# A change to a kernel

A Trainium2 kernel in raw Bass. Each change is traced through the code before it is run; then its result is given, and at the end why.

## The inputs

From the reference program:

~~~python
D_MODEL = 1024
BATCH = 1
SEQ = 512
DEPTH = 2
N_META = 16
EXPAND = 2
D_INNER = EXPAND * D_MODEL
N_A = DEPTH // 2
N_B = DEPTH - N_A
GLA_HEADS = 4
GLA_DK_TOTAL = D_INNER // 2
GLA_HEAD_K = GLA_DK_TOTAL // GLA_HEADS
GLA_HEAD_V = D_INNER // GLA_HEADS
GLA_GATE_RANK = 16
GLA_GATE_NORMALIZER = 16.0
GLA_CHUNK = 16
GLA_IN_COLS = 2 * GLA_DK_TOTAL + D_INNER + GLA_GATE_RANK + D_INNER
FOX_HEADS = 16
FOX_HEAD_DIM = D_INNER // FOX_HEADS
FOX_BLOCK = 128
FOX_IN_COLS = 2 * D_INNER
KV_COLS = 2 * D_INNER + FOX_HEADS
RMS_EPS = 1e-6
NEG_INF = -1e30
kernel_name = "gla_fox_yoco_meta_hybrid"
_drawn_inputs = setup_inputs
def setup_inputs(seed: int = 0) -> dict:
    key = jax.random.key(seed)
    ks = jax.random.split(key, 16)
    f32 = jnp.float32
    nrm = lambda k, shape, scale: jax.random.normal(k, shape, f32) * scale
    return {
        "x": nrm(ks[0], (BATCH, SEQ, D_MODEL), 1.0),
        "meta_tokens": nrm(ks[1], (N_META, D_MODEL), 1.0),
        "norm_g": 1.0 + nrm(ks[2], (DEPTH, D_MODEL), 0.02),
        "gla_w_in": nrm(ks[3], (N_A, D_MODEL, GLA_IN_COLS), D_MODEL ** -0.5),
        "gla_w_gate_up": nrm(ks[4], (N_A, GLA_GATE_RANK, GLA_DK_TOTAL), GLA_GATE_RANK ** -0.5),
        "gla_b_gate": nrm(ks[5], (N_A, GLA_DK_TOTAL), 0.02),
        "gla_head_norm_g": 1.0 + nrm(ks[6], (N_A, GLA_HEAD_V), 0.02),
        "gla_w_out": nrm(ks[7], (N_A, D_INNER, D_MODEL), 0.5 * D_INNER ** -0.5),
        "kv_norm_g": 1.0 + nrm(ks[8], (D_MODEL,), 0.02),
        "fox_w_kv": nrm(ks[9], (D_MODEL, KV_COLS), D_MODEL ** -0.5),
        "fox_b_forget": nrm(ks[10], (FOX_HEADS,), 0.02),
        "fox_w_in": nrm(ks[11], (N_B, D_MODEL, FOX_IN_COLS), D_MODEL ** -0.5),
        "fox_w_out": nrm(ks[12], (N_B, D_INNER, D_MODEL), 0.5 * D_INNER ** -0.5),
        "final_norm_g": 1.0 + nrm(ks[13], (D_MODEL,), 0.02),
    }
def setup_inputs(seed=0):
    import zlib
    import numpy as np
    out = dict(_drawn_inputs(seed))
    spreads = {}
    factors = {'norm_g': 4.274,
     'gla_b_gate': 8.0,
     'gla_head_norm_g': 8.0,
     'kv_norm_g': 8.0,
     'fox_b_forget': 8.0,
     'final_norm_g': 2.746}
    for name, (base, spread) in spreads.items():
        noise = np.random.default_rng([zlib.crc32(name.encode()), seed]).standard_normal(out[name].shape)
        drawn = base * np.exp(spread * noise) if base else spread * noise
        out[name] = __import__('jax').numpy.asarray(drawn.astype(out[name].dtype))
    for name, factor in factors.items():
        out[name] = (out[name] * factor).astype(out[name].dtype)
    return out
~~~

## The kernel

This version passes the check below. Parts that the changes do not touch are left out, as marked.

~~~python
import concourse.bass as bass
from concourse import mybir
from contextlib import ExitStack
F32 = mybir.dt.float32
F32R = mybir.dt.float32r
I32 = mybir.dt.int32
ALU = mybir.AluOpType
ACT = mybir.ActivationFunctionType
AX = mybir.AxisListType
P = 128
D_MODEL = 1024
D_INNER = 2 * D_MODEL
META = 16
SEQ = 512
T = META + SEQ
# ... lines 16 to 20 left out
CH = 1024
GLA_HEADS = 4
GLA_DK, GLA_DV = D_INNER // 2 // GLA_HEADS, D_INNER // GLA_HEADS
CT, VT = GLA_DK // P, GLA_DV // P
# ... lines 25 to 27 left out
FOX_HEADS = 16
FOX_Q_SCALE = (D_INNER // FOX_HEADS) ** -0.5
YT = D_INNER // P
EPS = 1e-6
LO_RING, HI_RING = 6, 4
# ... lines 33 to 35 left out
C_ONES = C_HEAD + FOX_HEADS
# ... lines 37 to 62 left out
S0, NS = 2, 12
# ... lines 64 to 72 left out
def strassen(h):
    return S0 <= h < NS
def fox_group(h):
    return (h + 1) // VH if h + 1 < FOX_HEADS and (h + 1) % VH == 0 else None
def fox_step(h):
    group = fox_group(h)
    jobs = [] if strassen(h) else [f"r{h}"]
    if h + 1 == FOX_HEADS:
        return jobs + [f"a{h}"]
    jobs += [f"k{h + 1}"]
    ends = [] if group is None else [f"m{group}"]
    jobs += [f"a{h}"] + ends if strassen(h + 1) else ends + [f"q{h + 1}", f"a{h}"]
    return jobs + ([] if group is None else [f"u{group}"])
def fox_chunks(h):
    group = fox_group(h)
    chunks = [] if strassen(h) else [f"r{h}"]
    if h + 1 < FOX_HEADS:
        chunks += [f"k{h + 1}"]
        chunks += [f"r{h + 1}", f"q{h + 1}", f"e{h + 1}"] if strassen(h + 1) else [f"q{h + 1}"]
    return chunks + ([] if group is None else [f"u{group}{c}" for c in range(VH)])
JOBS = (["LOW"] + [j for h in range(GLA_HEADS) for j in gla_jobs(h)] + [f"W{d}" for d in range(KT)]
        + ["LOWF", "m0", "k0", "u0", "q0"] + [j for h in range(FOX_HEADS) for j in fox_step(h)] + [f"w{d}" for d in range(KT)])
# ... lines 95 to 98 left out
for _job in JOBS:
# ... lines 100 to 121 left out
    _area = PLACE[_job] if _area is None else _area
    BEFORE[_job] = _last.get(_area)
    _last[_area] = _job
CHUNKS = ([c for h in range(GLA_HEADS) for c in gla_strips(h)] + [f"W{d}{half}" for d in range(KT) for half in "ab"]
          + ["k0", "u00", "u01", "u02", "u03", "q0"] + [x for h in range(FOX_HEADS) for x in fox_chunks(h)]
          + [f"w{d}{half}" for d in range(KT) for half in "ab"])
CHUNK = {c: n for n, c in enumerate(CHUNKS)}
LOADED = [c for c in CHUNKS if c[0] != "e"]
AT = {c: n for n, c in enumerate(LOADED)}
LOADS = [sum(CHUNKS[m][0] != "e" for m in range(n % LO_RING, n + 1, LO_RING)) for n in range(len(CHUNKS))]
PRODUCTS = (1, 5, 2, 6, 7, 4, 3)
def made(h, product):
    return len(PRODUCTS) * (h - S0) + PRODUCTS.index(product) + 1
OUTPUTS = ("11", "n5", "m", "22", "21", "12")
def output(h, name):
    return len(OUTPUTS) * (h - S0) + OUTPUTS.index(name) + 1
# ... lines 138 to 141 left out
def program(nc, xT, consts, vecs, w_low, w_up, w_all, w_f, out, rows_out):
    with ExitStack() as c:
# ... lines 144 to 157 left out
        with ExitStack() as one:
            y = sb("y", [P, YT, T], F32, one)
            raw = sb("raw", [P, LO_RING, CH], F32, one)
        y_lo = sb("y_lo", [P, YT, T], F32R)
        w_lo = sb("w_lo", [P, LO_RING, CH], F32R)
        w_hi = sb("w_hi", [P, HI_RING, CH], F32R)
# ... lines 164 to 173 left out
        with ExitStack() as one:
# ... lines 175 to 180 left out
            s2 = sb("s2", [P, CT, T], F32, one)
# ... lines 182 to 202 left out
        with ExitStack() as one:
# ... lines 204 to 206 left out
            with ExitStack() as two_:
# ... lines 208 to 211 left out
                with ExitStack() as three:
# ... lines 213 to 218 left out
                    cum_t = sb("cum_t", [P, NBLK, FOX_HEADS], F32, three)
# ... lines 220 to 227 left out
                    s1_hi = sb("s1_hi", [P, CH // 2], F32R, three)
                    with ExitStack() as four:
                        s1_raw = sb("s1_raw", [P, CH // 2], F32, four)
                    s1_lo = sb("s1_lo", [P, CH // 2], F32R, three)
                    sb("f_rest", [P, 2 * KT * T - 2 * SEQ - 2 * T - VH * P - SUB_ALL - NBLK * FOX_HEADS - 2 * AF_ALL - PR_W[1] - 3 * NBLK - CH], F32, three)
# ... lines 233 to 241 left out
        fb, f_a, f_t, f_u = (y[0:FOX_HEADS, i, :] for i in (15, 14, 13, 12))
# ... lines 243 to 285 left out
        sums = nc.dram_tensor("sums", (FOX_HEADS, T), F32, kind="Internal").ap()
        h_loaded = [sem(f"h_loaded{k}") for k in range(KT)]
        w_loaded = [sem(f"w_loaded{n}") for n in range(LO_RING)]
# ... lines 289 to 307 left out
        t_made, thi_made, tlo_made, sum_made, s1hi_made, s1lo_made, prod_done = (
            sem(n) for n in ("t_made", "thi_made", "tlo_made", "sum_made", "s1hi_made", "s1lo_made", "prod_done"))
# ... lines 310 to 329 left out
        def wait_slot(pe, job):
            b = BEFORE[job]
            if b is None:
# ... lines 333 to 370 left out
        def wait_chunk_used(eng, n):
            name = CHUNKS[n]
            if name[0] == "u":
                g, part = int(name[1]), int(name[2])
                if part < VH - 1:
                    eng.wait_ge(u_used, (VH - 1) * g + part + 1)
                else:
                    eng.wait_ge(job_done, JOB[f"u{g}"] + 1)
            elif name[0] in "rqe" and strassen(int(name[1:])):
                eng.wait_ge(prod_done, made(int(name[1:]), {"r": 2, "e": 3, "q": 4}[name[0]]))
            elif name[0] not in "Ww":
                eng.wait_ge(job_done, JOB[name] + 1)
            elif name[2] == "b":
                eng.wait_ge(job_done, JOB[name[0:2]] + 1)
            else:
                eng.wait_ge(half_done, int(name[1]) + 1 + (KT if name[0] == "w" else 0))
# ... lines 387 to 390 left out
        def _(sp):
            def load(n):
                if n >= LO_RING:
                    wait_chunk_used(sp, n - LO_RING)
                sp.dma_start(raw[:, n % LO_RING, :], w_all[AT[CHUNKS[n]]]).then_inc(w_loaded[n % LO_RING], 16)
            for k in range(KT):
                sp.dma_start(hT[:, k, :], xT[:, k, :]).then_inc(h_loaded[k], 16)
                if k == 0:
                    sp.dma_start(raw[:, 0, 0:CH // 2], w_all[0, :, 0:CH // 2]).then_inc(first_loaded, 16)
                if k == 2:
                    sp.dma_start(raw[:, 0, CH // 2:CH], w_all[0, :, CH // 2:CH]).then_inc(w_loaded[0], 16)
# ... lines 402 to 415 left out
                    sp.wait_ge(biased, NBLK * h)
                else:
                    sp.wait_ge(f_cum, 1)
                    sp.dma_start(sums, fb).then_inc(sums_kept, 16)
                    sp.wait_ge(sums_kept, 16)
                for b in range(NBLK):
                    n = KEYS[b]
                    sp.dma_start(sub[:, SUB_AT[b]:SUB_AT[b] + n], sums[h:h + 1, 0:n].to_broadcast([P, n])).then_inc(sub_loaded[b], 16)
            spread = {CHUNK["u01"] + LO_RING: 0}
            spread.update({CHUNK[f"k{h}"] + LO_RING: h for h in range(1, FOX_HEADS)})
            spill = {CHUNK["r1"] + LO_RING: 0}
            spill.update({CHUNK[f"q{h + 1}"] + LO_RING: h for h in range(1, NS - 1)})
            back = {CHUNK[f"e{NS - 1}"] + LO_RING + 1 + h // 2: h for h in range(0, NS - 1, 2)}
            keep = {CHUNK[f"W{d + 1}b"] + LO_RING: d for d in range(1, KT - 1)}
            keep.update({CHUNK["W1b"] + LO_RING: 0, CHUNK["k0"] + LO_RING: KT - 1})
            for n in range(4, len(CHUNKS)):
                if n in spread:
                    spread_sums(spread[n])
                if n in keep:
                    d = keep[n]
                    sp.wait_ge(h_made, d + 1)
                    sp.dma_start(h_keep[:, d, :], hT[:, d, META:T]).then_inc(h_kept, 16)
                if n == CHUNK["w0b"] + LO_RING:
                    done(sp, f"a{FOX_HEADS - 1}")
                    for d in range(KT):
                        sp.dma_start(hT[:, d, META:T], h_keep[:, d, :]).then_inc(h_loaded[d], 16)
                if n in spill:
                    h = spill[n]
                    sp.wait_ge(fy_made, h + 1)
                    sp.dma_start(y_keep[h], fsr(h)).then_inc(y_kept, 16)
                if n in back:
                    sp.wait_ge(prod_done, made(NS - 1, PRODUCTS[-1]))
                    sp.wait_ge(y_kept, 16 * (NS - 1))
                    for h in range(back[n], min(back[n] + 2, NS - 1)):
                        sp.dma_start(y[:, h, 0:SEQ], y_keep[h]).then_inc(y_back, 16)
                if CHUNKS[n][0] != "e":
                    load(n)
            for d in range(0, KT, 2):
                sp.wait_ge(final_made, d // 2 + 1)
                sp.dma_start(out[:, d:d + 2, :], hT[:, d:d + 2, META:META + HS]).then_inc(stored, 16)
            for b in range(2):
                sp.wait_ge(row_dve, b + 1)
                sp.dma_start(rows_out[b * BLK:(b + 1) * BLK, BANK:2 * BANK], t_rows[b][1]).then_inc(stored, 16)
            sp.wait_ge(stored, 16 * (KT // 2 + 2))
            sp.wait_ge(stored_act, 16 * 2)
        @block.gpsimd
        def _(pool):
            nc.gpsimd.memset(y_lo[0:R_ALL, 12:15, :].bitcast(F32), 0.0).then_inc(g_stack_zeroed, 1)
            pool.wait_ge(cst_loaded, 16)
            def mask_sums(h):
                for b in range(NBLK):
# ... lines 467 to 497 stand in the diff
            def split(n):
                if n >= len(CHUNKS):
                    return
                name = CHUNKS[n]
                if name[0] == "e":
                    act.wait_ge(sum_made, 4 * (int(name[1:]) - S0 + 1))
                else:
                    act.wait_ge(w_loaded[n % LO_RING], 16 * LOADS[n])
                    if name[0] == "q" and strassen(int(name[1:])):
                        act.wait_ge(sum_made, 4 * (int(name[1:]) - S0) + 2)
                if n >= HI_RING:
                    wait_chunk_used(act, n - HI_RING)
                nc.scalar.activation(w_hi[:, n % HI_RING, :], raw[:, n % LO_RING, :], ACT.Copy).then_inc(hi_made, 1)
            def ahead(name):
                split(CHUNK[name] + AHEAD)
            hi_next = [CHUNK[f"W{KT - 1}b"] + AHEAD + 1]
            def split_to(name):
                while hi_next[0] <= CHUNK[name]:
                    split(hi_next[0])
                    hi_next[0] += 1
            def root(name, n_values):
                n = ROOTS.index(name)
                act.wait_ge(sums_done, n + 1)
                if n:
                    act.wait_ge(rstd_made, n)
                nc.scalar.activation(two(sq[:, 0, :]), halves(4), ACT.Sqrt, scale=1.0 / n_values, bias=eps).then_inc(rooted, 1)
            act.dma_start(vec[:], vecs).then_inc(vec_loaded, 16)
            act.dma_start(low_raw[:], w_low).then_inc(low_loaded, 16)
            act.dma_start(up, w_up.rearrange("r (a n) -> (r a) n", n=P)).then_inc(up_loaded, 16)
            act.wait_ge(zeroed, 2)
            nc.scalar.activation(rtok[:, 0:1], eps, ACT.Sqrt)
            act.wait_ge(vec_loaded, 16)
            for k in range(KT):
                act.wait_ge(h_loaded[k], 16)
                nc.scalar.activation(xh[:, k, :], hT[:, k, :], ACT.Copy, scale=vec[:, G_NORM0 + k:G_NORM0 + k + 1]).then_inc(xh_made, 1)
                if k == 0:
                    act.wait_ge(first_loaded, 16)
                    nc.scalar.activation(w_hi[:, 0, 0:CH // 2], raw[:, 0, 0:CH // 2], ACT.Copy).then_inc(first_hi, 1)
                if k == 2:
                    act.wait_ge(w_loaded[0], 16)
                    nc.scalar.activation(w_hi[:, 0, CH // 2:CH], raw[:, 0, CH // 2:CH], ACT.Copy).then_inc(hi_made, 1)
            act.wait_ge(up_loaded, 16)
            nc.scalar.activation(up_h, up, ACT.Copy).then_inc(up_hi, 1)
            split(1)
            split(2)
            for k in range(KT):
                if k >= 2:
                    act.wait_ge(added, max(1, k - 2))
                nc.scalar.activation(sq[:, k % 2, :], hT[:, k, :], ACT.Square).then_inc(squared, 1)
            done(act, "LOW")
            def glow_group(n):
# ... lines 549 to 566 left out
            def gate_abs(h, t):
# ... lines 568 to 571 left out
                nc.scalar.activation(s1[:, t, :], s2[:, t, :], ACT.Abs, bias=vec[:, col:col + 1]).then_inc(g_abs, 1)
# ... lines 573 to 584 left out
            def decays(h):
# ... lines 586 to 591 left out
                v = s2[:, :, 0:SEQ].rearrange("p t (a h n) -> p t a h n", h=2, n=32)
# ... lines 593 to 603 left out
                nc.scalar.activation(kb[:], s2[:, :, 0:SEQ], ACT.Exp, scale=-1 / GATE_NORM).then_inc(exp_made, 1)
# ... lines 605 to 732 left out
            H = FOX_HEADS
# ... lines 734 to 744 left out
            def summed_queries_hi(h):
                act.wait_ge(out_made, output(h, "21"))
                act.wait_ge(score_done, GLA_HEADS + NBLK * h)
                nc.scalar.activation(fq_hi[:], fkf[:, 0:SEQ], ACT.Copy).then_inc(qhi_made, 1)
            def keep_first(h):
                act.wait_ge(prod_done, made(h, 1))
                if h > S0:
                    act.wait_ge(out_made, output(h - 1, "12"))
                nc.scalar.activation(first, bank(0, 0, HS), ACT.Copy).then_inc(copied, 1)
            def sum_hi_first(h):
                act.wait_ge(sum_made, 4 * (h - S0) + 1)
                if h > S0:
                    act.wait_ge(prod_done, made(h - 1, 5))
                nc.scalar.activation(s1_hi[:], s1_raw[:], ACT.Copy).then_inc(s1hi_made, 1)
# ... lines 759 to 786 left out
            def fox_gate(h):
                if strassen(h):
# ... lines 789 to 802 left out
                nc.scalar.activation(a_hi[:, 512:928], bank(5, 0, 416), ACT.Copy).then_inc(ahi_made, 1)
                if h == 0:
                    act.wait_ge(stack_zeroed, 4)
                nc.scalar.activation(a_hi[R_LO:R_ALL, 1376:1408], bank(5, 416, 448, 0, META), ACT.Copy)
                nc.scalar.activation(a_hi[R_HI:META, 1376:1408], bank(5, 416, 448, 0, META), ACT.Copy).then_inc(ahi_made, 1)
                nc.scalar.activation(a_hi[:, 928:1376], bank(6, 0, 448), ACT.Copy).then_inc(ahi_made, 1)
            def z_high(n0, n1):
                for i in range(n0, n1):
                    act.wait_ge(fy_made, i + 1)
                    if i == 0:
                        act.wait_ge(y_back, 16 * (NS - 1))
                    nc.scalar.activation(z_hi[:, i, :], y[:, i, 0:SEQ], ACT.Copy).then_inc(zhi_made, 1)
            done(act, "LOWF")
            x = slot("LOWF")
            for r, part in ((32, f_a), (64, f_t), (96, f_u)):
                nc.scalar.activation(two(part), psum[r:r + H, x * BANK:(x + 2) * BANK].rearrange("p (h n) -> p h n", h=2)[:, :, 0:HALF],
                                     ACT.Copy).then_inc(f_copied, 1)
            end_groups_out(0)
            split_to("u02")
            act.wait_ge(x2_normed, 1)
            nc.scalar.activation(x2h[:, 0:4, :], x2n[:, 0:4, :], ACT.Copy).then_inc(x2h_made, 1)
            act.wait_ge(f_logit, 1)
            nc.scalar.activation(f_t, fb, ACT.Abs, bias=vec[0:H, B_F:B_F + 1]).then_inc(f_act, 1)
            act.wait_ge(f_act, 1)
            nc.scalar.activation(f_t, f_t, ACT.Exp, scale=-1.0).then_inc(f_act, 1)
            keys_hi(0)
            act.wait_ge(f_act, 2)
            nc.scalar.activation(f_t, f_t, ACT.Ln, bias=1.0).then_inc(f_act, 1)
            act.wait_ge(x2_normed, 2)
            nc.scalar.activation(x2h[:, 4:8, :], x2n[:, 4:8, :], ACT.Copy).then_inc(x2h_made, 1)
            split_to("u03")
            end_values_hi(0)
            split_to("q0")
            split_to("r0")
            split_to("k1")
            fox_values_hi(0)
            queries_hi(0)
            for h in range(H):
                g = fox_group(h)
                if h + 1 < H and strassen(h + 1):
                    n = h + 1
                    split_to(f"r{n}")
                    if n == S0 or fox_group(h - 1) is not None:
                        sum_hi_first(n)
                    split_to(f"q{n}")
                    softmax(h)
                    fox_gate(h)
                    split_to(f"e{n}")
                    keep_first(n)
                    keys_hi(n)
                    if g is None:
# ... lines 854 to 863 stand in the diff
                        end_groups_out(g)
                        split_to(f"u{g}2")
                        end_values_hi(g)
                        split_to(f"u{g}3")
                        split_to(f"k{n + 1}")
                        split_to(f"r{n + 1}")
                        fox_values_hi(g)
                    continue
                if strassen(h):
                    split_to(f"q{h + 1}")
                else:
                    split_to(CHUNKS[CHUNK[f"r{h}"] + AHEAD])
                if h + 1 == H:
                    z_high(8, 11)
                softmax(h)
                if g is not None:
                    split_to(f"u{g}0")
                elif h + 1 < H:
                    split_to(CHUNKS[CHUNK[f"k{h + 1}"] + AHEAD])
                else:
                    z_high(11, 12)
                fox_gate(h)
                if h + 1 < H:
                    keys_hi(h + 1)
                else:
                    split_to(CHUNKS[CHUNK["w0a"] + AHEAD])
                probs_hi(h)
                if h == 0:
                    for n in range(4):
                        act.wait_ge(t_made, 4)
                        nc.scalar.activation(t_hi[:, n], t_raw[:, n], ACT.Copy).then_inc(thi_made, 1)
                if h + 1 == H:
                    z_high(12, H - 1)
                if h == H - 2:
                    done(act, f"k{H - 1}")
                    z_high(0, 4)
                if h + 1 < H:
                    if g is not None:
                        split_to(f"u{g}1")
                        end_groups_out(g)
                    else:
                        split_to(CHUNKS[CHUNK[f"q{h + 1}"] + AHEAD])
                    queries_hi(h + 1)
                if g is not None:
                    split_to(f"u{g}2")
                    split_to(f"u{g}3")
                    end_values_hi(g)
                    split_to(f"r{h + 1}")
                    split_to(f"k{h + 2}")
                    fox_values_hi(g)
                    split_to(f"q{h + 2}")
# ... lines 915 to 951 left out
        def _(dve):
            def split(n):
# ... lines 954 to 957 left out
                if name[0] == "r" and strassen(int(name[1:])):
                    dve.wait_ge(sum_made, 4 * (int(name[1:]) - S0 + 1))
                nc.vector.tensor_tensor(w_lo[:, n % LO_RING, :], raw[:, n % LO_RING, :], w_hi[:, n % HI_RING, :].bitcast(F32),
                                        ALU.subtract).then_inc(lo_made, 1)
            def ahead(name):
                split(CHUNK[name] + AHEAD)
            lo_next = [CHUNK["u00"]]
            def split_to(name):
                while lo_next[0] <= CHUNK[name]:
                    split(lo_next[0])
                    lo_next[0] += 1
            def tt(out, a, b, op, made):
                nc.vector.tensor_tensor(out, a, b, op).then_inc(made, 1)
# ... lines 971 to 979 left out
            for k in range(KT):
# ... lines 981 to 983 left out
                if k == 0:
                    dve.wait_ge(first_hi, 1)
                    tt(w_lo[:, 0, 0:CH // 2], raw[:, 0, 0:CH // 2], w_hi[:, 0, 0:CH // 2].bitcast(F32), ALU.subtract, first_lo)
                if k == 2:
                    dve.wait_ge(hi_made, 1)
                    tt(w_lo[:, 0, CH // 2:CH], raw[:, 0, CH // 2:CH], w_hi[:, 0, CH // 2:CH].bitcast(F32), ALU.subtract, lo_made)
# ... lines 990 to 993 left out
            for k in range(1, KT):
                dve.wait_ge(squared, k + 1)
                if k == 1:
                    tt(acc[:], sq[:, 0, :], sq[:, 1, :], ALU.add, added)
                else:
                    dve.wait_ge(added, k - 1)
                    tt(acc[:], acc[:], sq[:, k % 2, :], ALU.add, added)
            dve.wait_ge(glow_copied, 1)
            tt(two(glow), halves(slot("LOW"), RANK), two(glow_groups[0]), ALU.add, glow_summed)
# ... lines 1003 to 1010 left out
            for n in (1, 2):
                dve.wait_ge(glow_copied, n + 1)
                dve.wait_ge(glow_summed, n)
                tt(glow, glow, glow_groups[n], ALU.add, glow_summed)
            split(3)
            dve.wait_ge(rstd_made, 1)
            def gate_read(h, t):
# ... lines 1018 to 1020 left out
                tt(two(s2[:, t, :]), halves(slot(f"G{h}{t}")), two(rstd[:]), ALU.mult, g_read)
            def gate_min(h, t):
                dve.wait_ge(g_abs, 2 * h + t + 1)
                col = B_GATE + h * CT + t
                nc.vector.tensor_scalar(s2[:, t, :], s2[:, t, :], vec[:, col:col + 1], 0.0, ALU.add, ALU.min).then_inc(g_min, 1)
            def gate_sums(h):
                dve.wait_ge(g_ln, h + 1)
                dve.wait_ge(g_min, 2 * h + 2)
                tt(s2[:], s2[:], s1[:], ALU.subtract, g_log)
                dve.wait_ge(g_log, h + 1)
                for t in range(CT):
                    nc.vector.tensor_tensor_scan(b_[:, t, :], reset, s2[:, t, :], 0.0, ALU.mult, ALU.add).then_inc(g_cum, 1)
# ... lines 1033 to 1038 left out
            def decays(h):
# ... lines 1040 to 1043 left out
                minus_at(s2, 64, 31)
# ... lines 1045 to 1051 left out
                minus_at(s2, 128, 127)
# ... lines 1053 to 1128 left out
            def gla_out(h, v):
# ... lines 1130 to 1134 left out
                if v == 1:
                    dve.wait_ge(sums_done, h + 1)
                    tt(acc[:], sq[:, 0, :], sq[:, 1, :], ALU.add, hacc_made)
                elif v > 1:
                    dve.wait_ge(hacc_made, 3 * h + v - 1)
                    tt(acc[:], acc[:], sq[:, v % 2, :], ALU.add, hacc_made)
# ... lines 1141 to 1228 left out
            head_norm(3)
            y_low(3)
            ahead("W0b")
            dve.wait_ge(f_loaded, 16)
            tt(f_w[:], f_raw[:], vec[:, G_KV:G_KV + KT].rearrange("p (k n) -> p k n", n=1).to_broadcast([P, KT, RANK]), ALU.mult, f_w_made)
            for d in range(KT):
                if 0 < d < KT - 1:
                    ahead(f"W{d}a")
                done(dve, f"W{d}")
                tt(two(hT[:, d, :]), halves(slot(f"W{d}")), two(hT[:, d, :]), ALU.add, h_made)
                dve.wait_ge(sq_made, d + 1)
                if d == 1:
                    dve.wait_ge(sums_done, 5)
                    tt(acc[:], sq[:, 0, :], sq[:, 1, :], ALU.add, acc_made)
                elif d > 1:
                    dve.wait_ge(acc_made, d - 1)
                    tt(acc[:], acc[:], sq[:, d % 2, :], ALU.add, acc_made)
                dve.wait_ge(zh_made, d + 1)
                dve.wait_ge(h_made, d + 1)
                nc.vector.scalar_tensor_tensor(zl[:, d, :], hT[:, d, :], vec[:, G_KV + d:G_KV + d + 1], zh[:, d, :].bitcast(F32),
                                               op0=ALU.mult, op1=ALU.subtract).then_inc(zl_made, 1)
                if 0 < d < KT - 1:
                    ahead(f"W{d}b")
            dve.wait_ge(h_made, KT)
            dve.wait_ge(f_w_made, 1)
            tt(z_end[:], hT[:, :, SEQ:T], vec[:, G_KV:G_KV + KT].rearrange("p (k n) -> p k n", n=1).to_broadcast([P, KT, META]), ALU.mult, z_end_made)
            H = FOX_HEADS
            U_ORDER = (3, 2, 0, 1)
            nc.vector.memset(fv_end[0:R_ALL, :].bitcast(F32), 0.0).then_inc(stack_zeroed, 1)
            nc.vector.memset(a_hi[0:R_ALL, AF_AT[NBLK]:AF_ALL].bitcast(F32), 0.0).then_inc(stack_zeroed, 1)
            done(dve, "m0")
            split_to("u00")
            inverse("x2", rstd[:])
            def fox_key(h):
                done(dve, f"k{h}")
                if h:
                    dve.wait_ge(khi_made, h)
                    dve.wait_ge(klo_made, h)
                    if strassen(h - 1):
                        dve.wait_ge(qhi_made, h)
                        dve.wait_ge(qlo_made, h)
                nc.vector.scalar_tensor_tensor(two(fkf[:]), halves(slot(f"k{h}")), -FOX_Q_SCALE if strassen(h) else FOX_Q_SCALE, two(rstd[:]),
                                               op0=ALU.mult, op1=ALU.mult).then_inc(kf_made, 1)
            def keys_lo(h):
                dve.wait_ge(khi_made, h + 1)
                dve.wait_ge(kf_made, h + 1)
                tt(fk_lo[:], fkf[:], fk_hi[:].bitcast(F32), ALU.subtract, klo_made)
            def queries_lo(h):
                dve.wait_ge(qhi_made, h + 1)
                tt(fq_lo[:], bank(slot(f"q{h}")), fq_hi[:].bitcast(F32), ALU.subtract, qlo_made)
            def summed_queries_lo(h):
# ... lines 1280 to 1285 stand in the diff
                dve.wait_ge(y_kept, 16 * (h - 1))
                two_first = first.rearrange("p (a n) -> p a n", a=1).to_broadcast([P, 2, HS])
                tt(two(fsr(h)), two(bank(7)), two_first, ALU.add, out_made)
                dve.wait_ge(out_made, output(h, "11"))
                tt(first, bank(1, 0, HS), fsr(h)[:, HS:SEQ], ALU.add, out_made)
            def second_sums(h):
                dve.wait_ge(prod_done, made(h, 7))
                dve.wait_ge(khi_made, h + 1)
                dve.wait_ge(klo_made, h + 1)
                tt(fkf[:, 0:HS], bank(0, HS, SEQ), fsr(h)[:, HS:SEQ], ALU.add, out_made)
                dve.wait_ge(out_made, output(h, "n5"))
                tt(fkf[:, HS:SEQ], bank(0, HS, SEQ), first, ALU.add, out_made)
                dve.wait_ge(prod_done, made(h, 4))
                dve.wait_ge(out_made, output(h, "m"))
                tt(fkf[:, 0:HS], bank(2, 0, HS), fkf[:, 0:HS], ALU.add, out_made)
            def last_sum_of(h):
                dve.wait_ge(prod_done, made(h, 3))
                dve.wait_ge(out_made, output(h, "m"))
                tt(fsr(h)[:, HS:SEQ], bank(0, 0, HS), first, ALU.add, out_made)
            def sum_lo_first(h):
                dve.wait_ge(s1hi_made, h - S0 + 1)
                dve.wait_ge(sum_made, 4 * (h - S0) + 3)
                tt(s1_lo[:], s1_raw[:], s1_hi[:].bitcast(F32), ALU.subtract, s1lo_made)
            def end_values_sum(g):
                parts = end_groups(g)
                dve.wait_ge(end_copied, 3 * g + 1)
                tt(parts[0], bank(slot(f"m{g}"), 0, VH * P, 0, META), parts[1], ALU.add, end_sum)
                for n in (2, 3):
                    dve.wait_ge(end_copied, 3 * g + n)
                    dve.wait_ge(end_sum, 3 * g + n - 1)
                    tt(parts[0], parts[0], parts[n], ALU.add, end_sum)
            def end_values_lo(g):
                dve.wait_ge(end_hi, 2 * g + 2)
                nc.vector.scalar_tensor_tensor(fv_end[R_LO:R_ALL, :], end_groups(g)[0], rtok[0:META, NBLK:NBLK + 1], fv_end[0:META, :].bitcast(F32),
                                               op0=ALU.mult, op1=ALU.subtract).then_inc(end_lo, 1)
            def fox_values_lo(g):
                for n, b in enumerate(U_ORDER):
                    dve.wait_ge(fvhi_made, NBLK * g + n + 1)
                    nc.vector.scalar_tensor_tensor(fv_lo[:, b, :], bank(4 + b), rtok[:, b:b + 1], fv_hi[:, b, :].bitcast(F32),
                                                   op0=ALU.mult, op1=ALU.subtract).then_inc(fvlo_made, 1)
            def scores(b):
                return (bank(7, 272, 416), bank(7, 0, 272), bank(6, 0, 400), halves(4))[b]
            def subtract_sums(h, b):
                n = KEYS[b]
                dve.wait_ge(score_done, GLA_HEADS + NBLK * h + max(b, 1) + 1)
                dve.wait_ge(sub_made, NBLK * h + b + 1)
                if h:
                    dve.wait_ge(prob_done, h)
                o, off = pr[b][:, 0:n], sub[:, SUB_AT[b]:SUB_AT[b] + n]
                if b == NBLK - 1:
                    o, off = two(o), two(off)
                nc.vector.scalar_tensor_tensor(o, off, cum_t[:, b, h:h + 1], scores(b), op0=ALU.subtract, op1=ALU.subtract).then_inc(biased, 1)
# ... lines 1338 to 1389 left out
            tt(two(fb), halves(x, H), two(f_a), ALU.add, f_sum)
            for n, part in enumerate((f_t, f_u)):
                dve.wait_ge(f_copied, n + 2)
                dve.wait_ge(f_sum, n + 1)
                tt(fb, fb, part, ALU.add, f_sum)
# ... lines 1395 to 1400 left out
            nc.vector.tensor_scalar(fb, fb, vec[0:H, B_F:B_F + 1], 0.0, ALU.add, ALU.min).then_inc(f_min, 1)
# ... lines 1402 to 1409 left out
            nc.vector.tensor_tensor_scan(fb, ones[0:H, 0:1].to_broadcast([H, T]), f_t, 0.0, ALU.mult, ALU.add).then_inc(f_cum, 1)
            x = slot("m0") + 1
            dve.wait_ge(rtok_done, 1)
            nc.vector.tensor_copy(rtok[:, 0:NBLK], bank(x, ROOT_AT, ROOT_AT + NBLK * 32).rearrange("p (b n) -> p b n", n=32)[:, :, 0]).then_inc(rtok_made, 1)
            nc.vector.tensor_copy(rtok[0:META, NBLK:NBLK + 1], bank(x, ROOT_AT + 128, ROOT_AT + 129, 0, META)).then_inc(rtok_made, 1)
            split_to("u02")
            norm_lo(0)
            end_values_sum(0)
            dve.wait_ge(cum_done, 1)
            nc.vector.tensor_copy(cum_t[:].rearrange("p b h -> p (b h)"), bank(x, CUM_AT, CUM_AT + NBLK * H)).then_inc(cum_made, 1)
            split_to("u03")
            norm_lo(1)
            dve.wait_ge(rtok_made, 4)
            end_values_lo(0)
            split_to("q0")
            split_to("r0")
            fox_values_lo(0)
            queries_lo(0)
            def token_sums():
                x11, x12, x21, x22 = quarter(x2n, 0, 0), quarter(x2n, 0, 1), quarter(x2n, 1, 0), quarter(x2n, 1, 1)
                dve.wait_ge(sums_kept, 16)
                dve.wait_ge(end_lo, 1)
                tt(t_raw[:, 0], x11, x12, ALU.subtract, t_made)
                dve.wait_ge(t_made, 1)
                nc.vector.scalar_tensor_tensor(t_raw[:, 1], t_raw[:, 0], -1.0, x22, op0=ALU.mult, op1=ALU.subtract).then_inc(t_made, 1)
                tt(t_raw[:, 2], x22, x12, ALU.subtract, t_made)
                dve.wait_ge(t_made, 2)
                nc.vector.scalar_tensor_tensor(t_raw[:, 3], t_raw[:, 1], -1.0, x21, op0=ALU.mult, op1=ALU.subtract).then_inc(t_made, 1)
            for h in range(H):
                g = fox_group(h)
                if h + 1 < H and strassen(h + 1):
                    n = h + 1
                    if h >= S0:
                        last_sum_of(h)
                        split_to(f"r{n}")
                    maxima(h)
                    split_to(f"r{n}")
                    sum_lo_first(n)
                    if h + 1 == S0:
                        for i in range(4):
                            dve.wait_ge(thi_made, i + 1)
                            tt(t_lo[:, i], t_raw[:, i], t_hi[:, i].bitcast(F32), ALU.subtract, tlo_made)
                    scale_probs(h)
                    fox_key(n)
                    split_to(f"q{n}")
                    keys_lo(n)
                    split_to(f"e{n}")
                    probs_lo(h)
                    first_sums(n)
                    second_sums(n)
                    if g is None:
# ... lines 1461 to 1466 stand in the diff
                        done(dve, f"m{g}")
                        split_to(f"u{g}0")
                        end_values_sum(g)
                        split_to(f"u{g}1")
# ... lines 1471 to 1476 stand in the diff
                if strassen(h):
                    last_sum_of(h)
                maxima(h)
                if strassen(h):
                    split_to(f"q{h + 1}")
                elif h + 1 < H:
                    split_to(CHUNKS[CHUNK[f"r{h}"] + AHEAD])
                scale_probs(h)
                if h + 1 == H:
                    z_low(8, 11)
                if h + 1 < H:
                    if g is None:
                        split_to(CHUNKS[CHUNK[f"k{h + 1}"] + AHEAD])
                    fox_key(h + 1)
                    keys_lo(h + 1)
                else:
                    split_to(CHUNKS[CHUNK[f"r{h}"] + AHEAD])
                    z_low(11, 12)
                    split_to(CHUNKS[CHUNK["w0a"] + AHEAD])
                probs_lo(h)
                if h == 0:
                    token_sums()
                if h + 1 == H:
                    z_low(12, H - 1)
                if h == H - 2:
                    z_low(0, 4)
                elif g is not None:
                    done(dve, f"m{g}")
                    split_to(f"u{g}1")
                elif S0 < h + 1 < H:
                    split_to(CHUNKS[CHUNK[f"q{h + 1}"] + AHEAD])
# ... lines 1508 to 1513 stand in the diff
                    split_to(f"u{g}2")
                    end_values_sum(g)
                    split_to(f"u{g}3")
                    end_values_lo(g)
                    split_to(f"r{h + 1}")
                    split_to(f"k{h + 2}")
                    fox_values_lo(g)
                    split_to(f"q{h + 2}")
                if h == H - 2:
                    z_low(4, 8)
            z_low(H - 1, H)
            ahead("w0b")
            for d in range(KT - 1):
                if d:
                    ahead(f"w{d}a")
                done(dve, f"w{d}")
                dve.wait_ge(h_loaded[d], 32)
                tt(hT[:, d, META:T], bank(slot(f"w{d}")), hT[:, d, META:T], ALU.add, o_made)
                dve.wait_ge(sq_made, KT + d + 1)
                if d == 1:
                    tt(acc[:, 0:SEQ], sq[:, 0, 0:SEQ], sq[:, 1, 0:SEQ], ALU.add, acc_made)
                elif d > 1:
                    dve.wait_ge(acc_made, KT - 1 + d - 1)
                    tt(acc[:, 0:SEQ], acc[:, 0:SEQ], sq[:, d % 2, 0:SEQ], ALU.add, acc_made)
                if d:
                    ahead(f"w{d}b")
            d = KT - 1
            ahead(f"w{d}a")
            ahead(f"w{d}b")
            dve.wait_ge(h_loaded[d], 32)
            def last_add(half):
                if half:
                    done(dve, f"w{d}")
                else:
                    dve.wait_ge(tail_done, 1)
                cols = slice(META + half * HS, META + half * HS + HS)
                tt(hT[:, d, cols], bank(slot(f"w{d}") + half, 0, HS), hT[:, d, cols], ALU.add, o_made)
            def last_roots(half):
                dve.wait_ge(tail_rooted, half + 1)
                nc.vector.reciprocal(t_inv[:, 2 * half:2 * half + 2], t_root[:, 2 * half:2 * half + 2]).then_inc(tail_root, 1)
                dve.wait_ge(tail_root, half + 1)
            def last_scale(d0):
                dve.wait_ge(tail_spread, 1)
                dve.wait_ge(scaled, KT)
                roots = bank(SPREAD, 0, HS).rearrange("p (a n) -> p a n", a=1).to_broadcast([P, 2, HS])
                tt(hT[:, d0:d0 + 2, META:META + HS], hT[:, d0:d0 + 2, META:META + HS], roots, ALU.mult, final_made)
            last_add(0)
            dve.wait_ge(sq_made, KT + KT)
            dve.wait_ge(acc_made, KT - 1 + d - 1)
            tt(acc[:, 0:HS], acc[:, 0:HS], sq[:, d % 2, 0:HS], ALU.add, acc_made)
            last_roots(0)
# ... lines 1565 to 1579 left out
        def _(pe):
            def weights(name):
                n = CHUNK[name]
                pe.wait_ge(lo_made, n + 1)
                return w_hi[:, n % HI_RING, :].rearrange("p (k n) -> p k n", n=P), w_lo[:, n % LO_RING, :].rearrange("p (k n) -> p k n", n=P)
            def project(parts, w, x, ktiles, first, last, before=None):
                for k in ktiles:
                    if before is not None:
# ... lines 1588 to 1802 left out
            def end_values(g):
# ... lines 1804 to 1806 left out
                for k in range(KT):
                    if k % 2 == 0:
                        n = CHUNK[f"u{g}{k // 2}"]
                        pe.wait_ge(w_loaded[n % LO_RING], 16 * LOADS[n])
                    r = 32 * (k % 4)
                    w = raw[:, CHUNK[f"u{g}{k // 2}"] % LO_RING, :].rearrange("p (k n) -> p k n", k=2)
# ... lines 1813 to 1816 left out
            def sums_by_token():
                pe.wait_ge(f_cum, 1)
                pe.wait_ge(rtok_made, 4)
                for b in range(NBLK):
                    i = nc.tensor.transpose(bank(slot("m0") + 1, CUM_AT + FOX_HEADS * b, CUM_AT + FOX_HEADS * (b + 1)),
                                            fb[:, META + BLK * b:META + BLK * (b + 1)], ident[0:FOX_HEADS, 0:FOX_HEADS])
                i.then_inc(cum_done, 1)
            def fox_values(g):
# ... lines 1825 to 1829 left out
                for part in range(VH):
                    n = CHUNK[f"u{g}{part}"]
                    pe.wait_ge(lo_made, n + 1)
                    w = [m.rearrange("p (k n) -> p k n", k=2) for m in (w_hi[:, n % HI_RING, :], w_lo[:, n % LO_RING, :])]
# ... lines 1834 to 1900 left out
            H = FOX_HEADS
# ... lines 1902 to 1910 left out
            def product(o, w, k0, x):
# ... lines 1912 to 1914 left out
                i.then_inc(prod_done, 1)
# ... lines 1916 to 1920 left out
            def first_products(h):
                i = h - S0
# ... lines 1923 to 1935 left out
            def middle_products(h):
                product(bank(7, HS, SEQ), weights(f"e{h}"), 0, mt2)
                w = weights(f"q{h}")
                pe.wait_ge(copied, h - S0 + 1)
# ... lines 1940 to 1945 left out
            for h in range(H):
                n = 4 if h % VH == 0 else 0 if strassen(h) else 2
# ... lines 1948 to 1950 left out
                if strassen(h):
# ... lines 1952 to 1967 left out
                last = fox_group(h) is not None
                if h + 1 < H and strassen(h + 1):
# ... lines 1970 to 1974 left out
                    if last:
                        end_values(fox_group(h))
                    last_product(h + 1)
                    if last:
                        fox_values(fox_group(h))
                    continue
                if strassen(h):
# ... lines 1982 to 2039 left out
def kernel(x, meta_tokens, norm_g, gla_w_in, gla_w_gate_up, gla_b_gate, gla_head_norm_g, gla_w_out, kv_norm_g,
# ... lines 2041 to 2057 left out
    for name in LOADED:
        n = int("".join(x for x in name if x.isdigit()))
        if name[0] in "Ww":
            half_rows = name[-1] == "b"
            chunks.append(rows(wo1 if name[0] == "W" else wo2, CH * half_rows, KT, n * P, P))
# ... lines 2063 to 2077 left out
    vec[0:FOX_HEADS, B_F] = arr(fox_b_forget)
# ... lines 2079 to 2085 left out
    for h in range(FOX_HEADS):
# ... lines 2087 to 2089 left out
    ins = {
# ... lines 2091 to 2096 left out
        "w_f": strip(wkv, 2 * D_INNER, FOX_HEADS).reshape(P, KT, RANK),
# ... lines 2098 to 2107 left out
~~~

## The check

Each version is built for the chip and then run in the instruction-level simulator with its race detector on. The run must end, and the outputs must be finite and agree with the reference within bounds. A version can fail by a data race, a semaphore race, a deadlock, NaN or inf, wrong values, a read of memory that it has not written, or a refusal by the build. The simulator fills memory that was never written with NaN and refuses most reads of bytes that still belong to an earlier tile.

## Change 1, to the kernel above

~~~diff
--- before.py
+++ after.py
@@ -467,31 +467,9 @@
                     pool.wait_ge(sub_loaded[b], 16 * (h + 1))
                     diag = sub[:, SUB_AT[b] + KEYS[b] - BLK:SUB_AT[b] + KEYS[b]]
                     nc.gpsimd.tensor_tensor(diag, diag, above, ALU.add).then_inc(sub_made, 1)
-            def weight_sums(h):
-                i = h - S0
-                r, q, e = (CHUNK[f"{x}{h}"] for x in "rqe")
-                w11, w12 = raw[:, r % LO_RING, 0:CH // 2], raw[:, r % LO_RING, CH // 2:CH]
-                w21, w22 = raw[:, q % LO_RING, 0:CH // 2], raw[:, q % LO_RING, CH // 2:CH]
-                s2, s4 = raw[:, e % LO_RING, 0:CH // 2], raw[:, e % LO_RING, CH // 2:CH]
-                for n in (r, q):
-                    pool.wait_ge(w_loaded[n % LO_RING], 16 * LOADS[n])
-                if i:
-                    pool.wait_ge(prod_done, made(h - 1, 5))
-                nc.gpsimd.tensor_tensor(s1_raw[:], w21, w22, ALU.add).then_inc(sum_made, 1)
-                pool.wait_ge(sum_made, 4 * i + 1)
-                nc.gpsimd.tensor_tensor(w21, w21, w11, ALU.add).then_inc(sum_made, 1)
-                wait_chunk_used(pool, e - LO_RING)
-                nc.gpsimd.tensor_tensor(s2, s1_raw[:], w11, ALU.add).then_inc(sum_made, 1)
-                pool.wait_ge(sum_made, 4 * i + 3)
-                nc.gpsimd.tensor_tensor(s4, s2, w12, ALU.add).then_inc(sum_made, 1)
             mask_sums(0)
             for h in range(FOX_HEADS):
-                late = fox_group(h) is not None
-                if late and h + 1 < FOX_HEADS:
-                    mask_sums(h + 1)
-                if strassen(h + 2):
-                    weight_sums(h + 2)
-                if not late and h + 1 < FOX_HEADS:
+                if h + 1 < FOX_HEADS:
                     mask_sums(h + 1)
         @block.scalar
         def _(act):
@@ -854,10 +832,10 @@
                         split_to(f"k{n + 1}")
                     probs_hi(h)
                     if g is None:
+                        summed_queries_hi(n)
                         if strassen(n + 1):
                             split_to(f"r{n + 1}")
                             sum_hi_first(n + 1)
-                        summed_queries_hi(n)
                     else:
                         split_to(f"u{g}1")
                         summed_queries_hi(n)
@@ -1280,6 +1258,23 @@
                 dve.wait_ge(qhi_made, h + 1)
                 dve.wait_ge(out_made, output(h, "21"))
                 tt(fq_lo[:], fkf[:, 0:SEQ], fq_hi[:].bitcast(F32), ALU.subtract, qlo_made)
+            def weight_sums(h):
+                i = h - S0
+                r, q, e = (CHUNK[f"{x}{h}"] for x in "rqe")
+                w11, w12 = raw[:, r % LO_RING, 0:CH // 2], raw[:, r % LO_RING, CH // 2:CH]
+                w21, w22 = raw[:, q % LO_RING, 0:CH // 2], raw[:, q % LO_RING, CH // 2:CH]
+                s2, s4 = raw[:, e % LO_RING, 0:CH // 2], raw[:, e % LO_RING, CH // 2:CH]
+                for n in (r, q):
+                    dve.wait_ge(w_loaded[n % LO_RING], 16 * LOADS[n])
+                if i:
+                    dve.wait_ge(prod_done, made(h - 1, 5))
+                nc.vector.tensor_tensor(s1_raw[:], w21, w22, ALU.add).then_inc(sum_made, 1)
+                dve.wait_ge(sum_made, 4 * i + 1)
+                nc.vector.tensor_tensor(w21, w21, w11, ALU.add).then_inc(sum_made, 1)
+                wait_chunk_used(dve, e - LO_RING)
+                nc.vector.tensor_tensor(s2, s1_raw[:], w11, ALU.add).then_inc(sum_made, 1)
+                dve.wait_ge(sum_made, 4 * i + 3)
+                nc.vector.tensor_tensor(s4, s2, w12, ALU.add).then_inc(sum_made, 1)
             def first_sums(h):
                 dve.wait_ge(prod_done, made(h, 6))
                 dve.wait_ge(copied, h - S0 + 1)
@@ -1461,6 +1456,8 @@
                         split_to(f"k{n + 1}")
                         summed_queries_lo(n)
                         fox_out(h)
+                        if strassen(h + 2):
+                            weight_sums(h + 2)
                     else:
                         summed_queries_lo(n)
                         fox_out(h)
@@ -1471,6 +1468,7 @@
                         end_values_lo(g)
                         split_to(f"u{g}2")
                         split_to(f"u{g}3")
+                        weight_sums(h + 2)
                         split_to(f"k{n + 1}")
                         fox_values_lo(g)
                     continue
@@ -1508,6 +1506,8 @@
                 if h + 1 < H:
                     queries_lo(h + 1)
                 fox_out(h)
+                if h == 0:
+                    weight_sums(S0)
                 if h == H - 2:
                     split_to(CHUNKS[CHUNK[f"q{h + 1}"] + AHEAD])
                 if g is not None:
~~~

### Trace

1. Hunks in the diff's order.
 - Pool: `weight_sums` goes (writers of `s1_raw`, `raw` slots q and e, increments of `sum_made`). `mask_sums(h + 1)` now runs for each h.
 - ACT, `g is None`: `summed_queries_hi(n)` moves ahead of `split_to(f"r{n + 1}")` and `sum_hi_first(n + 1)`.
 - DVE: the same `weight_sums` body, on `nc.vector`.
 - DVE calls: after `fox_out(h)` when g is None; after `split_to(f"u{g}3")` when g is set; `weight_sums(S0)` at h = 0.

2. Coverage. With VH = 4 (four `u` parts), `fox_group` is set at h = 3, 7, 11. `strassen` holds for 2..11. Calls: h=0→2, h=1→3, h=2→4, h=3→5, then on to h=9→11. At h=10, `strassen(12)` is false. h=11 does not enter the branch, since `strassen(12)` is false. Each of 2..11 is summed once and in order, so `sum_made` targets 4i+1..4i+4 stay right.

3. Chunk numbers, with r0 = B: k1=B+1, q1=+2, r1=+3, k2=+4, r2=+5, q2=+6, e2=+7, k3=+8, r3=+9, q3=+10, e3=+11, k4=+12, r4=+13, q4=+14, e4=+15, u10..u13=+16..19, k5=+20, r5=+21, q5=+22, e5=+23.

4. Does DVE block itself? Its `split` of an r chunk waits `sum_made >= 4 * (h - S0 + 1)`, now its own increment, so the sums must come first in program order. AHEAD: DVE's last `ahead("W6b")` must end at k0, as `lo_next` starts at u00; k0 is W6b+3, so AHEAD = 3. At h=0 the furthest DVE split is k1+3 = B+4 = k2, short of r2. At h=1 it goes to k3 (B+8) before `weight_sums(3)`, short of r3. At h=3 it goes to u13 (B+19), then `weight_sums(5)`, then k5; r5 comes at h=4. Each r split follows its sums.

5. First trip, h=0. `weight_sums(2)` waits for r2 and q2. SP's load of r2 needs B-1 = q0 used, and q2 needs B = r0 used. Jobs q0 and r0 precede a0 in `JOBS`, and the call follows `fox_out(0)`. Spread 1 sits at k1+6 = B+7 and spill 0 at B+9, both beyond q2. `wait_chunk_used(e2 - 6)` is k1, already waited for by `fox_key(1)`. No later DVE work is needed.

6. h=1. `weight_sums(3)` needs load B+9 (r1 used, spill 0: `fy_made >= 1`) and B+10 (k2 used, spread 2: `biased >= 8`, given by `maxima(1)`, which runs earlier). `made(2, 5)` = 2 and r2 used = `made(2, 2)` = 3 are both below what `second_sums(2)` has waited for, `made(2, 4)` = 6. h=2: r4 needs e2 used (`made(2, 3)` = 7), q4 needs k3 done, k4's spill needs `fy_made >= 2`, and spread 3 at B+14 needs `biased >= 12`. All are earlier work.

7. Group trip, h=3, is the tightest. `weight_sums(5)` waits for r5 (B+21), whose load needs e4 used: `made(4, 3)`, from PE's `last_product(4)`. Its inputs come from `split_to("e4")` and `second_sums(4)`, all issued before. q5 needs u10 used, and e5-6 = B+17 = u11 needs `u_used >= 5`; both come from PE's `fox_values(1)`. PE waits there for `lo_made` of each part, and DVE's `split_to("u13")` stands before the sums. `fox_out(3)` is before them too, so SP's spill 3 at B+20 (`fy_made >= 4`) is met. Is PE held by `fox_values_lo(1)`, placed after the sums? It only drains the result of that job. Waits inside left-out `fox_values` lines are not visible; the printed ones close. h=7 has the same layout: e9-6 = u21, `u_used >= 8`.

8. ACT order. `sum_hi_first(n + 1)` waits `sum_made`, now produced by DVE after `summed_queries_lo(n)`, which waits `qhi_made >= n's count` from ACT. In the old order that would be a cycle; in the new one `summed_queries_hi(n)` is issued first. For h=1, `sum_made >= 5` then depends on `fox_out(1)`, whose ACT inputs (`softmax`, `fox_gate`, `probs_hi`) precede. In the g branch ACT issues `split_to("r5")`, which waits for the load and u11's use but for no sum. `split_to("q5")` at h=4 waits for `sum_made >= 14`, issued at DVE's h=3.

9. Memory. `raw` leaves its stack before `w_lo` is allocated, and `s1_raw` leaves before `s1_lo`, so the low parts appear to overlay them. Could a DVE low write spoil a sum input? Split r waits for all four sums. Split q follows `hi_made`, which follows 4i+2, but it only writes slot q; does `s4 = s2 + w12` read slot q? No, it reads the e and r slots, and anyway q's split is issued an iteration later. Overwriting `s1_raw` needs `made(h-1, 5)`: by then PE has used `s1_hi` and `s1_lo`, whose makers read `s1_raw`. `s1_lo`'s DVE write is behind that same wait. The e slot is written after the old chunk's use is waited for.

10. Reads after writes on DVE. The Trainium skill's VectorE page warns that its DRAIN does not make a same-engine read-after-write safe without a semaphore. `w21 += w11` and `s2` follow a wait for 4i+1, and `s4` follows 4i+3. In-order increments from a strict FIFO engine make 4i+3 cover `s2`. Later DVE readers: split q follows `hi_made`, which follows 4i+2, split e follows `hi_made` after 4(i+1), and `sum_lo_first` waits 4i+3.

11. Operands: fp32 SBUF, P partitions from 0, legal for VectorE. `s2` is local and hides the outer `s2` only in the body. `wait_chunk_used` and `made` are visible at program level.

12. Pool. `mask_sums(h+1)` waits `sub_loaded >= 16 * (h + 2)`. SP reloads `sub` only after `biased`, and DVE's biasing waits `sub_made`. Nothing in those waits used the removed sums.

13. Weighing. No cycle or unordered access appears. The riskiest new access is DVE's write of s2/s4 of e5 into u11's slot at h=3, closed by `wait_chunk_used(dve, e - LO_RING)` with `split_to(f"u{g}3")` ahead of it. The residue is in the left-out PE lines. The forecast is that the run completes with right values.

Verdict before the run: it passes the check (chance of passing: 88 in 100).

### Result

The version passed the check. It also gave the right result on a Trainium2 chip.

## Why change 1 passed

A near version deadlocked:

~~~text
DeadlockException: Deadlock detected!
simulate(): machine quiescent with 17 timeline(s) still parked — deadlock:
  core 0 I-1576: parked on SemWait { wait: SyncWait { sync_type: semaphore, id: 187, ant_name: Some("sum_made"), wait_mode: sem_ge_imm, wait_value: Some(5), wait_reg: None }, receive_overhead_ns: 4 }
  core 0 I-260: parked on SemWait { wait: SyncWait { sync_type: semaphore, id: 249, ant_name: Some("fy_made"), wait_mode: sem_ge_imm, wait_value: Some(2), wait_reg: None }, receive_overhead_ns: 0 }
[cut]
~~~

From that version to this one:

~~~diff
--- before.py
+++ after.py
@@ -833,8 +833,8 @@
                     probs_hi(h)
                     if g is None:
+                        summed_queries_hi(n)
                         if strassen(n + 1):
                             split_to(f"r{n + 1}")
                             sum_hi_first(n + 1)
-                        summed_queries_hi(n)
                     else:
                         split_to(f"u{g}1")
~~~

The tight place is the `g is None` branch on ACT and DVE. DVE now makes the sums for h + 2 after `summed_queries_lo(n)` and `fox_out(h)`. The first of these waits for `qhi_made`, which comes from ACT's `summed_queries_hi(n)`. ACT's `sum_hi_first(n + 1)` waits for `sum_made`, which DVE now raises.

The passing version issues `summed_queries_hi(n)` before `sum_hi_first(n + 1)`, so the chain runs one way only. The near version has them reversed. At h = 1, n = 2, ACT waits in `sum_hi_first(3)` for 4 * (3 - 2) + 1 = 5, which is the printed `sum_made` wait of I-1576. DVE is then likely held at `qhi_made` (that wait is cut from the message), so it reaches neither `weight_sums(3)` nor `fox_out(1)`. SP waits for `fy_made` 2, which is the spill of h = 1 placed before the load of k4, as I-260 shows.

The rule is from the code: each queue meets its waits in program order, so a wait must not stand ahead of work that its own producer needs. In the earlier kernel Pool ran `weight_sums`, outside DVE's queue, so ACT's old order was harmless.

The trace in hindsight. Step 8 decided it: it names the exact cycle of the old ACT order and the line that breaks it, though step 13 ranks the u11 slot as riskier. Recounted: chunk numbers B+5 to B+23, AHEAD = 3, `made(2, 4)` = 6, `made(2, 3)` = 7, `u_used` 5 and 8, `sum_made` 14; all hold. Step 7 rested on left-out lines of `fox_values` and `last_product`, and step 9 on the left-out PE lines that use `s1_hi` and `s1_lo`. The simulator pass settles these for the simulated run, and the separate chip run gave right values.

To carry over. When work moves from one engine's queue to another, check every engine that waits for its semaphore: no such wait may stand ahead of an instruction that the new queue needs before it reaches the moved work.
